# A change to a kernel

A Trainium2 kernel in raw Bass. Each change is traced through the code before it is run; then its result is given, and at the end why.

## The inputs

From the reference program:

~~~python
D_MODEL = 1024
BATCH = 1
SEQ = 1024
DEPTH = 1
PLE_DIM = 256
D_MIX = D_MODEL
GDN_HEADS = 4
GDN_DK = 128
GDN_DV = 128
GDN_QK_W = GDN_HEADS * GDN_DK
GDN_V_W = GDN_HEADS * GDN_DV
GDN_CONV = 4
GDN_CHUNK = 64
CONF_CH = D_MIX - GDN_V_W
CONF_WIDTH = 31
N_GROUPS = 8
EXPERTS_PER_GROUP = 8
N_EXPERTS = N_GROUPS * EXPERTS_PER_GROUP
TOP_K = 2
D_EXPERT = 256
MOE_BLOCK = 128
EPS = 1e-6
IN_COLS = 2 * GDN_QK_W + 2 * GDN_V_W + 2 * GDN_HEADS + 2 * CONF_CH
kernel_name = 'hybrid_gdn_conformer_hmoe_block'
_drawn_inputs = setup_inputs
def setup_inputs(seed: int = 0) -> dict:
    key = jax.random.key(seed)
    ks = jax.random.split(key, 24)
    f32 = jnp.float32
    def nrm(k, shape, scale):
        return jax.random.normal(k, shape, f32) * scale
    def gain(k, shape):
        return 1.0 + 0.05 * jax.random.normal(k, shape, f32)
    dt = jnp.exp(jax.random.uniform(ks[5], (DEPTH, GDN_HEADS), f32, np.log(1e-3), np.log(1e-1)))
    return {
        'x': nrm(ks[0], (BATCH, SEQ, D_MODEL), 1.0),
        'p': nrm(ks[1], (DEPTH, BATCH, SEQ, PLE_DIM), 1.0),
        'g_mix': gain(ks[2], (DEPTH, D_MODEL)),
        'w_in': nrm(ks[3], (DEPTH, D_MODEL, IN_COLS), D_MODEL ** -0.5),
        'w_conv_qkv': nrm(ks[4], (DEPTH, GDN_CONV, 2 * GDN_QK_W + GDN_V_W), GDN_CONV ** -0.5),
        'a_log': jnp.log(jax.random.uniform(ks[6], (DEPTH, GDN_HEADS), f32, 1.0, 16.0)),
        'dt_bias': dt + jnp.log(-jnp.expm1(-dt)),
        'g_gdn_out': gain(ks[7], (DEPTH, GDN_DV)),
        'b_glu': nrm(ks[8], (DEPTH, 2 * CONF_CH), 0.02),
        'w_conv_dw': nrm(ks[9], (DEPTH, CONF_WIDTH, CONF_CH), CONF_WIDTH ** -0.5),
        'b_conv_dw': nrm(ks[10], (DEPTH, CONF_CH), 0.02),
        'ln_conv_g': gain(ks[11], (DEPTH, CONF_CH)),
        'ln_conv_b': nrm(ks[12], (DEPTH, CONF_CH), 0.02),
        'w_out': nrm(ks[13], (DEPTH, D_MIX, D_MODEL), D_MIX ** -0.5),
        'g_moe': gain(ks[14], (DEPTH, D_MODEL)),
        'w_group_router': nrm(ks[15], (DEPTH, D_MODEL, N_GROUPS), D_MODEL ** -0.5),
        'w_expert_router': nrm(ks[16], (DEPTH, D_MODEL, N_EXPERTS), D_MODEL ** -0.5),
        'w_up': nrm(ks[17], (DEPTH, N_EXPERTS, D_MODEL, 2 * D_EXPERT), D_MODEL ** -0.5),
        'w_down': nrm(ks[18], (DEPTH, N_EXPERTS, D_EXPERT, D_MODEL), D_EXPERT ** -0.5),
        'g_ple': gain(ks[19], (DEPTH, D_MODEL)),
        'w_ple_gate': nrm(ks[20], (DEPTH, D_MODEL, D_MODEL), D_MODEL ** -0.5),
        'w_ple_proj': nrm(ks[21], (DEPTH, PLE_DIM, D_MODEL), PLE_DIM ** -0.5),
        'g_final': gain(ks[22], (D_MODEL,)),
    }
def setup_inputs(seed=0):
    import zlib
    import numpy as np
    out = dict(_drawn_inputs(seed))
    spreads = {}
    factors = {'b_glu': 3.714, 'ln_conv_b': 4.496, 'g_ple': 6.908}
    for name, (base, spread) in spreads.items():
        noise = np.random.default_rng([zlib.crc32(name.encode()), seed]).standard_normal(out[name].shape)
        drawn = base * np.exp(spread * noise) if base else spread * noise
        out[name] = __import__('jax').numpy.asarray(drawn.astype(out[name].dtype))
    for name, factor in factors.items():
        out[name] = (out[name] * factor).astype(out[name].dtype)
    return out
~~~

## The kernel

This version passes the check below. Parts that the changes do not touch are left out, as marked.

~~~python
from contextlib import ExitStack
import concourse.bass as bass
from concourse import mybir
P = 128
F32 = mybir.dt.float32
F32R = mybir.dt.float32r
F16 = mybir.dt.float16
BF16 = mybir.dt.bfloat16
I32 = mybir.dt.int32
ALU = mybir.AluOpType
ACT = mybir.ActivationFunctionType
AX = mybir.AxisListType
ds = bass.ds
EPS = 1e-6
NEG = -1.0e30
class Steps:
# ... lines 17 to 26 left out
    def sem_at(self, name, i=0):
        return self.sem, self.base + i * len(self.names) + self.names.index(name) + 1
def hybrid_block_kernel(nc, x, p, g_mix, w_in, w_conv_qkv, a_log, dt_bias, g_gdn_out, b_glu,
                        w_conv_dw, b_conv_dw, ln_conv_g, ln_conv_b, w_out, g_moe, w_group_router,
                        w_expert_router, w_up, w_down, g_ple, w_ple_gate, w_ple_proj, g_final, out):
    T, D = x.shape[1], x.shape[2]
    NT, NJ = T // P, D // P
    H, DK = a_log.shape[1], g_gdn_out.shape[1]
# ... lines 35 to 38 left out
    NC_ = CF // P
# ... lines 40 to 42 left out
    CH = 64
# ... lines 44 to 59 left out
    def mm3(ps, lhs, rhs, first, last):
        for k, (a, b) in enumerate(((0, 0), (0, 1), (1, 0))):
            ins = nc.tensor.matmul(ps, lhs[a], rhs[b], start=first and k == 0, stop=last and k == 2)
        return ins
    with top:
# ... lines 65 to 79 left out
        DW = lambda k, m: vecT[:, 0, ds(k * NC_ + m, 1)]
        CQ = lambda k, m: vecT[:, 1, ds(k * NQ + m, 1)]
        R0 = KQ * NQ
        BGLU = lambda m: vecT[:, 1, ds(R0 + m, 1)]
        BDW = lambda m: vecT[:, 1, ds(R0 + 2 * NC_ + m, 1)]
        LNG = lambda m: vecT[:, 1, ds(R0 + 3 * NC_ + m, 1)]
        LNB = lambda m: vecT[:, 1, ds(R0 + 4 * NC_ + m, 1)]
# ... lines 87 to 92 left out
        a_norm = Steps(sem("act_norm"), ["sq0", "sq1"] + [n for t in range(2, NT) for n in (f"sq{t}", f"hi{t - 2}")] + [f"hi{NT - 2}", f"hi{NT - 1}", "vecs", "w_hi"])
        g_norm = Steps(sem("pool_norm"), ["idz", "id"] + [f"{n}{t}" for t in range(NT) for n in ("ms", "rs")])
# ... lines 95 to 97 left out
        with ExitStack() as c1:
# ... lines 99 to 102 left out
            ss = sb("ss", [P, NT], ctx=c1)
# ... lines 104 to 118 left out
            def _(act):
# ... lines 120 to 127 left out
                def square(t):
                    act.wait_ge(s_x[t], 16)
                    if t:
                        act.wait_ge(*a_norm.sem_at(f"sq{t - 1}"))
                    nc.scalar.activation(junk, xs[:, t, :], ACT.Square, accum_out=ss[:, t:t + 1]).then_inc(*a_norm(f"sq{t}"))
# ... lines 133 to 147 left out
            def _(pool):
# ... lines 149 to 153 left out
                for t in range(NT):
                    pool.wait_ge(*a_norm.sem_at(f"sq{t}"))
                    nc.gpsimd.tensor_scalar(ss[:, t:t + 1], ss[:, t:t + 1], 1.0 / D, EPS, ALU.mult, ALU.add).then_inc(*g_norm(f"ms{t}"))
                    pool.wait_ge(*g_norm.sem_at(f"ms{t}"))
                    nc.gpsimd.tensor_tensor(rs[:, t:t + 1], ss[:, t:t + 1], mh[:, 0:1], ALU.pow).then_inc(*g_norm(f"rs{t}"))
            @blk.vector
            def _(dve):
# ... lines 161 to 174 left out
                def low(t):
                    dve.wait_ge(*a_norm.sem_at(f"hi{t}"))
                    nc.vector.tensor_tensor(n1[1][:, :, t * P:(t + 1) * P], tmp[t % 2],
                                            n1[0][:, :, t * P:(t + 1) * P].bitcast(F32), ALU.subtract).then_inc(*v_norm(f"lo{t}"))
# ... lines 179 to 187 left out
                nc.vector.tensor_tensor(wl[0][:], wraw[0][:], wh[0][:].bitcast(F32), ALU.subtract).then_inc(*v_norm("w_lo"))
# ... lines 189 to 201 left out
        NB = 6
# ... lines 203 to 207 left out
        a_proj = Steps(sem("act_proj"), ["hi1", "hi2", "hi3", "gate0", "gate1", "hi4", "q0", "q1",
                                         "hi5", "k0", "k1", "hi6", "v0", "v1", "z0", "z1"], credit=True)
        v_names = ["lo3", "u0", "u1"]
        tap_names = [f"tap{k}" for k in range(KC)]
        cuts = [0, 7, 14, 21, KC]
        for n in range(4):
            if n:
                v_names.append(f"lo{n + 3}")
            v_names += tap_names[cuts[n]:cuts[n + 1]]
        short = [f"{c}tap{k}" for c in "qkv" for k in range(KQ)]
        v_names += ["csum", "next1"] + short[:2 * KQ] + ["next2"] + short[2 * KQ:]
        v_proj = Steps(sem("dve_proj"), v_names, credit=True)
        p_proj = Steps(sem("pe_proj"), [f"b{n}" for n in range(NB)], credit=True)
        s_pad = sem("s_pad")
        with ExitStack() as c2:
# ... lines 223 to 225 left out
            cin = [sb(f"cin{c}", [P, KQ - 1 + T], ctx=c2) for c in "qkv"]
# ... lines 227 to 232 left out
            def _(sp):
                def load(slot, freed, i, column):
                    sp.wait_ge(*v_proj.sem_at(freed, i))
                    sp.dma_start(wraw[slot][:], w_in_p[:, :, ds(column, P)]).then_inc(s_w[slot], 16)
# ... lines 237 to 247 left out
            def _(act):
                a_proj.give_credit(act)
                with act.Fori(0, NI2) as i:
# ... lines 251 to 254 left out
                    def drain(names, block, c):
# ... lines 256 to 258 left out
                        for h in range(2):
                            nc.scalar.activation(cin["qkv".index(c)][:, KQ - 1 + 512 * h:KQ - 1 + 512 * (h + 1)],
# ... lines 261 to 276 left out
                    for h in range(2):
                        nc.scalar.activation(zT[:, ds(i, 1), 512 * h:512 * (h + 1)], ps_b[2][:, h:h + 1, :],
# ... lines 279 to 282 left out
            def _(dve):
# ... lines 284 to 288 left out
                def low(n, i, name):
                    dve.wait_ge(*a_proj.sem_at(f"hi{n}", i))
                    nc.vector.tensor_tensor(wl[n % 2][:], wraw[n % 2][:], wh[n % 2][:].bitcast(F32),
                                            ALU.subtract).then_inc(*v_proj(name))
# ... lines 293 to 296 left out
                n1_, n2_ = v_names.index("next1"), v_names.index("next2")
                credit(v_names[:n1_])
                low(1, 0, "next1")
                dve.wait_ge(*v_proj.sem_at("next1", -1))
                credit(v_names[n1_ + 1:n2_])
                low(2, 0, "next2")
                dve.wait_ge(*v_proj.sem_at("next2", -1))
                credit(v_names[n2_ + 1:])
                def iteration(i, last=False):
                    def tap(k):
                        dst = convT[:, ds(i, 1), :].squeeze(1) if k % 2 == 0 else odd[:]
# ... lines 308 to 316 left out
                    def short_conv(c):
                        for k in range(KQ):
                            dst = qkvT[:, ds(3 * i + c, 1), :].squeeze(1)
                            src = cin[c][:, k:k + T]
                            if k == 0:
                                dve.wait_ge(*a_proj.sem_at(f"{'qkv'[c]}1", i))
                                ins = nc.vector.tensor_scalar(dst, src, CQ(0, 3 * i + c), None, ALU.mult)
                            else:
                                dve.wait_ge(*v_proj.sem_at(f"{'qkv'[c]}tap{k - 1}", i))
                                ins = nc.vector.scalar_tensor_tensor(dst, src, CQ(k, 3 * i + c), dst, ALU.mult, ALU.add)
                            ins.then_inc(*v_proj(f"{'qkv'[c]}tap{k}"))
# ... lines 328 to 343 left out
                    c = convT[:, ds(i, 1), :].squeeze(1)
# ... lines 345 to 365 left out
            def _(pe):
                p_proj.give_credit(pe)
                drained = [(v_proj, "u1"), (a_proj, "gate1"), (a_proj, "q1"), (a_proj, "k1"), (a_proj, "v1"), (a_proj, "z1")]
                with pe.Fori(0, NI2) as i:
                    for n in range(NB):
# ... lines 371 to 377 left out
                        who, step = drained[(n + 3) % NB]
                        pe.wait_ge(*who.sem_at(step, i - 1 if n < 3 else i))
# ... lines 380 to 386 left out
                for t in range(NT):
                    tok = slice(t * P, (t + 1) * P)
# ... lines 389 to 400 left out
        beta = sb("beta", [P, NT, H], ctx=gdn)
# ... lines 402 to 406 left out
        mhalf = sb("mhalf", [P, 2 * H], ctx=gdn)
        epst = sb("epst", [P, 2 * H], ctx=gdn)
        qscale = sb("qscale", [P, H], ctx=gdn)
        HB = [slice(0, CH), slice(CH, P)]
        s_dec = sem("s_dec")
        HF = [slice(0, 512), slice(512, 1024)]
        p_pre = Steps(sem("pe_pre"), ["sum0", "sum1", "D0", "B0", "E0", "gt0", "small", "D1", "B1", "E1", "var0", "var1",
                                      "D2", "B2", "E2", "D3", "B3", "E3"])
        v_pre = Steps(sem("dve_pre"), ["dev0", "dev1", "y", "ay", "be1", "beta", "ry", "sp", "g", "GT", "BI"]
# ... lines 416 to 422 left out
        with ExitStack() as c3:
# ... lines 424 to 437 left out
            sq = sb("sq", [P, NC_, T], ctx=c3)
# ... lines 439 to 455 left out
            def _(pool):
# ... lines 457 to 463 left out
                for m, v in ((ones, 1.0), (mh2, -0.5), (mhalf, -0.5), (epst, EPS), (qscale, float(DK) ** -0.5), (eye2, 0.0), (tri, 1.0), (ntri, 0.0), (negm, 0.0), (bd, 0.0), (rb[0], 0.0), (rb[1], 0.0)):
                    alone(nc.gpsimd.memset(m[:], v))
                for n, b in enumerate(HB):
# ... lines 467 to 476 left out
                for l in range(6):
                    w = 1 << l
                    nb = CH // (2 * w)
                    for b in HB:
# ... lines 481 to 487 left out
            def _(pe):
# ... lines 489 to 494 left out
                def decays(q):
                    hq = slice(8 * q, 8 * q + 8)
# ... lines 497 to 515 left out
                for n, b in enumerate(HB):
                    nc.tensor.matmul(ps_m[b, 0, :], tri[b, :], gf[b, :], start=True, stop=True)
                    nc.tensor.matmul(ps_m[b, 1, :], ones[b, 0:CH], gf[b, :], start=True, stop=True)
                nc.tensor.matmul(ps_m[:, 2, :], ones[HB[0], :], gf[HB[0], :], start=True, stop=True).then_inc(*p_pre("gt0"))
                pe.wait_ge(*p_pre.sem_at("gt0"))
                nc.tensor.matmul(ps_m[:, 3, :], ones[HB[1], :], gf[HB[1], :], start=True, stop=True).then_inc(*p_pre("small"))
                decays(1)
                for h in range(2):
                    pe.wait_ge(*a_pre.sem_at(f"sq{h}"))
                    for m in range(NC_):
                        last = nc.tensor.matmul(ps_s[h][:], ones[:], sq[:, m, HF[h]], start=m == 0, stop=m == NC_ - 1)
# ... lines 527 to 530 left out
            def _(act):
# ... lines 532 to 538 left out
                for h in range(2):
                    act.wait_ge(*v_pre.sem_at(f"dev{h}"))
                    nc.scalar.activation(sq[:, :, HF[h]], convT[:, :, HF[h]], ACT.Square).then_inc(*a_pre(f"sq{h}"))
                def decays(q):
# ... lines 543 to 545 left out
                    for b in range(2):
                        last = nc.scalar.activation(egt[:, 8 * q:8 * q + 8, HB[b]], ps_E[b][:], ACT.Exp)
# ... lines 548 to 561 left out
            def _(dve):
# ... lines 563 to 578 left out
                nc.vector.reciprocal(beta[:], sm["b1"][:]).then_inc(*v_pre("beta"))
# ... lines 580 to 588 left out
                wide = [P, TH, CH]
                nc.vector.tensor_tensor(GT[:], flat(sm["g"]).unsqueeze(2).to_broadcast(wide),
                                        tri[:].unsqueeze(1).to_broadcast(wide), ALU.mult).then_inc(*v_pre("GT"))
                nc.vector.tensor_tensor(BI[:], flat(beta).unsqueeze(2).to_broadcast(wide),
                                        eye2[:].unsqueeze(1).to_broadcast(wide), ALU.mult).then_inc(*v_pre("BI"))
                def decays(q):
                    dve.wait_ge(*p_pre.sem_at(f"D{q}"))
                    if q >= 2:
                        dve.wait_ge(*a_pre.sem_at(f"di{q - 2}"))
                    nc.vector.tensor_tensor(dm[q % 2][:], ps_D[q % 2][:], negm[:].unsqueeze(1).to_broadcast([P, 8, CH]),
                                            ALU.add).then_inc(*v_pre(f"dm{q}"))
                    dve.wait_ge(*p_pre.sem_at(f"B{q}"))
                    dve.wait_ge(*a_pre.sem_at(f"di{q}"))
                    nc.vector.tensor_tensor(dts[:, 8 * q:8 * q + 8, :], dti[:, 8 * q:8 * q + 8, :], ps_B[:],
                                            ALU.mult).then_inc(*v_pre(f"bs{q}"))
                decays(0)
                decays(1)
                for h in range(2):
                    dve.wait_ge(*p_pre.sem_at(f"var{h}"))
                    nc.vector.tensor_scalar(vr[:, HF[h]], ps_s[h][:], 1.0 / CF, EPS, ALU.mult, ALU.add).then_inc(*v_pre(f"var{h}"))
                dve.wait_ge(*a_pre.sem_at("gtb"))
                nc.vector.tensor_tensor(bege[:], beta[:], sm["gce"][:], ALU.mult).then_inc(*v_pre("bege"))
                nc.vector.tensor_copy(flat(sm["b1"]), ps_m[:, 0, :]).then_inc(*v_pre("gc"))
                dve.wait_ge(*v_pre.sem_at("gc"))
                nc.vector.tensor_tensor(flat(sm["dgc"]), ps_m[:, 1, :], flat(sm["b1"]), ALU.subtract).then_inc(*v_pre("dgc"))
                def inverse(h):
                    dve.wait_ge(*a_pre.sem_at(f"sd{h}"))
                    nc.vector.reciprocal(vr[:, HF[h]], vr[:, HF[h]]).then_inc(*v_pre(f"rc{h}"))
                def normed(h):
                    dve.wait_ge(*v_pre.sem_at(f"rc{h}"))
                    hw = [P, NC_, 512]
                    nc.vector.tensor_tensor(convT[:, :, HF[h]], convT[:, :, HF[h]], vr[:, HF[h]].unsqueeze(1).to_broadcast(hw),
                                            ALU.mult).then_inc(*v_pre(f"nrm{h}"))
                inverse(0)
                decays(2)
                inverse(1)
                normed(0)
                decays(3)
                normed(1)
        G2 = range(2)
        LV = range(1, 6)
        F4 = [P, H, P]
# ... lines 631 to 655 stand in the diff
        for g in G2:
            for b in G2:
                p_names += [f"W{b}{g}", f"dS{b}{g}", f"o{b}{g}"]
        p_names += both(["ty"])
        p_gdn = Steps(sem("pe_gdn"), p_names, credit=True)
        NM = 3
        with ExitStack() as c4:
            def two(name, shape):
                return [sb(f"{name}_{g}", shape, ctx=c4) for g in G2]
            qkvs = two("qkvs", [P, 3 * H, P])
            sqs = [t[:, 0:2 * H] for t in qkvs]
            ssq = two("ssq", [P, 2 * H])
            rr = two("rr", [P, 2 * H])
            so = two("so", [P, H])
            ro = two("ro", [P, H])
            qn, kn, kw, kd, vb = (two(n, F4) for n in ("qn", "kn", "kw", "kd", "vb"))
            knT, qnT, qdT = (two(n, F4) for n in ("knT", "qnT", "qdT"))
# ... lines 673 to 679 stand in the diff
            bank = [[psum(f"ps_g{g}{k}", [P, H, P], ctx=c4) for k in range(4)] for g in G2]
            half = [[b[:].rearrange("p h c -> p (h c)")[:, 0:H * CH].rearrange("p (h c) -> p h c", h=H) for b in bk] for bk in bank]
            s_zero = sem("s_zero")
            assert NC_ == NT // 2
            blk = c4.enter_context(nc.Block())
            def tile_rows(t, i, g):
                return t[:, ds((2 * i + g) * H, H), :]
            @blk.scalar
# ... lines 688 to 700 stand in the diff
                    for g in G2:
                        act.wait_ge(*p_gdn.sem_at(f"tkn{g}", i))
                        nc.scalar.activation(knT[g][:], bank[g][3][:], ACT.Copy).then_inc(*a_gdn(f"knT{g}"))
                    for g in G2:
                        act.wait_ge(*p_gdn.sem_at(f"tqn{g}", i))
                        nc.scalar.activation(qnT[g][:], bank[g][0][:], ACT.Copy).then_inc(*a_gdn(f"qnT{g}"))
                    for l in LV:
                        for g in G2:
                            act.wait_ge(*p_gdn.sem_at(f"U{l}{g}", i))
                            nc.scalar.activation(U[g][:], bank[g][3][:], ACT.Copy).then_inc(*a_gdn(f"U{l}{g}"))
                    for g in G2:
                        act.wait_ge(*p_gdn.sem_at(f"u{g}", i))
                        nc.scalar.activation(us[g][:], bank[g][1][:], ACT.Copy).then_inc(*a_gdn(f"u{g}"))
                    for g in G2:
                        act.wait_ge(*p_gdn.sem_at(f"wT{g}", i))
                        nc.scalar.activation(wT[g][:], bank[g][2][:], ACT.Copy).then_inc(*a_gdn(f"wT{g}"))
                    for g in G2:
                        nc.scalar.activation(zs[g][:], zT[:, :, ds((2 * i + g) * P, P)], ACT.Silu).then_inc(*a_gdn(f"zs{g}"))
                    nc.scalar.activation(convT[:, ds(i, 1), :], convT[:, ds(i, 1), :], ACT.Silu, scale=LNG(i), bias=LNB(i))
                    for g in G2:
                        act.wait_ge(*p_gdn.sem_at(f"o1{g}", i))
                        nc.scalar.activation(sqs[g][:, 0:H, :], bank[g][0][:], ACT.Square, scale=float(DK) ** -0.5).then_inc(*a_gdn(f"sqo{g}"))
            @blk.gpsimd
# ... lines 724 to 736 stand in the diff
                            if l == NM:
                                pool.wait_ge(*v_gdn.sem_at(f"Y0{g}", i))
                            if l >= NM:
                                pool.wait_ge(*p_gdn.sem_at(f"U{l - NM}{g}" if l > NM else f"X0{g}", i))
                            nc.gpsimd.tensor_tensor(ml[g][:, l % NM], LT[g][:], lev[:, l:l + 1, :].to_broadcast(F4), ALU.mult).then_inc(*g_gdn(f"m{l}{g}"))
                    def rows(to, table, name):
                        for g in G2:
                            pool.wait_ge(*v_gdn.sem_at(f"kn{g}", i))
                            nc.gpsimd.tensor_tensor(to[g][:], kn[g][:], table[:, ds(2 * i + g, 1), :].squeeze(1).unsqueeze(2).to_broadcast(F4),
                                                    ALU.mult).then_inc(*g_gdn(f"{name}{g}"))
                    level(0)
                    level(1)
                    level(2)
                    rows(kw, bege, "kw")
                    level(3)
                    rows(kd, edec, "kd")
                    level(4)
                    for g in G2:
                        pool.wait_ge(*a_gdn.sem_at(f"qnT{g}", i))
                        nc.gpsimd.tensor_tensor(qdT[g][:], qnT[g][:], tile_rows(egt, i, g), ALU.mult).then_inc(*g_gdn(f"qd{g}"))
                    level(5)
                    for g in G2:
                        pool.wait_ge(*v_gdn.sem_at(f"so{g}", i))
                        nc.gpsimd.tensor_tensor(so[g][:], so[g][:], epst[:, 0:H], ALU.add).then_inc(*g_gdn(f"mo{g}"))
                        pool.wait_ge(*g_gdn.sem_at(f"mo{g}", i))
                        nc.gpsimd.tensor_tensor(ro[g][:], so[g][:], mhalf[:, 0:H], ALU.pow).then_inc(*g_gdn(f"ro{g}"))
            @blk.vector
            def _(dve):
                def bc(a):
                    return a.unsqueeze(2).to_broadcast(F4)
                nc.vector.memset(S[0][:], 0.0).then_inc(s_zero, 1)
                for g in G2:
                    nc.vector.memset(LT[g][:], 0.0).then_inc(s_zero, 1)
# ... lines 770 to 786 stand in the diff
                            last = nc.vector.tensor_tensor(LT[g][b, :, b], half[g][1][b], tile_rows(dts, i, g)[b], ALU.mult)
                        last.then_inc(*v_gdn(f"LT{g}"))
                    for g in G2:
                        dve.wait_ge(*p_gdn.sem_at(f"QK{g}", i))
                        nc.vector.tensor_tensor(QKT[g][:], half[g][2], tile_rows(dti, i, g), ALU.mult).then_inc(*v_gdn(f"QKT{g}"))
                    for g in G2:
                        dve.wait_ge(*g_gdn.sem_at(f"m0{g}", i))
                        nc.vector.tensor_tensor(Y[g][:], ident[:].unsqueeze(1).to_broadcast(F4), ml[g][:, 0], ALU.subtract).then_inc(*v_gdn(f"Y0{g}"))
                    for g in G2:
                        dve.wait_ge(*p_gdn.sem_at(f"X0{g}", i))
                        nc.vector.tensor_tensor(X[g][:], ident[:].unsqueeze(1).to_broadcast(F4), bank[g][2][:], ALU.subtract).then_inc(*v_gdn(f"X0{g}"))
                    for l in LV:
                        for g in G2:
                            dve.wait_ge(*p_gdn.sem_at(f"Y{l}{g}", i))
                            nc.vector.tensor_tensor(Y[g][:], Y[g][:], bank[g][0][:], ALU.subtract).then_inc(*v_gdn(f"Y{l}{g}"))
                        if l < 5:
                            for g in G2:
# ... lines 804 to 813 stand in the diff
                                                               bank[g][2][:, h], ALU.mult, ALU.add).then_inc(*v_gdn(f"S{h}{b}{g}"))
                    for g in G2:
                        dve.wait_ge(*a_gdn.sem_at(f"sqo{g}", i))
                        nc.vector.tensor_reduce(so[g][:], sqs[g][:, 0:H], axis=AX.X, op=ALU.add).then_inc(*v_gdn(f"so{g}"))
                    for g in G2:
                        dve.wait_ge(*g_gdn.sem_at(f"ro{g}", i))
                        nc.vector.tensor_tensor(qn[g][:], bank[g][0][:], bc(ro[g][:]), ALU.mult).then_inc(*v_gdn(f"on{g}"))
                    for g in G2:
                        dve.wait_ge(*p_gdn.sem_at(f"ty{g}", i))
                        nc.vector.scalar_tensor_tensor(zT[:, :, ds((2 * i + g) * P, P)], bank[g][1][:], GOUT, zs[g][:],
                                                       ALU.mult, ALU.mult).then_inc(*v_gdn(f"y{g}"))
            @blk.tensor
            def _(pe):
                def heads(f):
                    for h in range(H):
                        last = f(h)
                    return last
                def blocks(f):
                    for b in HB:
                        for h in range(H):
                            last = f(b, h)
                    return last
                def mm(out, a, b, start=True, stop=True):
                    return nc.tensor.matmul(out, a, b, start=start, stop=stop)
# ... lines 838 to 844 stand in the diff
                                pe.wait_ge(*v_gdn.sem_at(f"y{g}", i - 1))
                            heads(lambda h: nc.tensor.transpose(bank[g][n][:, h], qkvs[g][:, H * n + h], ident[:])).then_inc(*p_gdn(f"t{c}{g}"))
                    for g in G2:
# ... lines 848 to 853 stand in the diff
                        blocks(lambda b, h: mm(half[g][1][b, h], knT[g][:, h, b], knT[g][:, h, b])).then_inc(*p_gdn(f"A{g}"))
                    for g in G2:
                        pe.wait_ge(*a_gdn.sem_at(f"qnT{g}", i))
                        pe.wait_ge(*v_gdn.sem_at(f"vb{g}", i))
                        blocks(lambda b, h: mm(half[g][2][b, h], knT[g][:, h, b], qnT[g][:, h, b])).then_inc(*p_gdn(f"QK{g}"))
                    for g in G2:
                        pe.wait_ge(*g_gdn.sem_at(f"m0{g}", i))
                        pe.wait_ge(*v_gdn.sem_at(f"QKT{g}", i))
                        heads(lambda h: mm(bank[g][2][:, h], ml[g][:, 0, h], ident[:])).then_inc(*p_gdn(f"X0{g}"))
                    for l in LV:
                        for g in G2:
                            pe.wait_ge(*g_gdn.sem_at(f"m{l}{g}", i))
                            pe.wait_ge(*v_gdn.sem_at(f"X{l - 1}{g}", i))
                            heads(lambda h: mm(bank[g][3][:, h], ml[g][:, l % NM, h], X[g][:, h])).then_inc(*p_gdn(f"U{l}{g}"))
                        for g in G2:
                            if l < 5:
                                pe.wait_ge(*a_gdn.sem_at(f"U{l}{g}", i))
                                heads(lambda h: mm(bank[g][2][:, h], Y[g][:, h], U[g][:, h])).then_inc(*p_gdn(f"X{l}{g}"))
                        for g in G2:
                            pe.wait_ge(*a_gdn.sem_at(f"U{l}{g}", i))
                            heads(lambda h: mm(bank[g][0][:, h], U[g][:, h], Y[g][:, h])).then_inc(*p_gdn(f"Y{l}{g}"))
                    for g in G2:
                        pe.wait_ge(*v_gdn.sem_at(f"Y5{g}", i))
                        heads(lambda h: mm(bank[g][1][:, h], Y[g][:, h], vb[g][:, h])).then_inc(*p_gdn(f"u{g}"))
                    for g in G2:
                        pe.wait_ge(*g_gdn.sem_at(f"kw{g}", i))
                        heads(lambda h: mm(bank[g][2][:, h], kw[g][:, h], Y[g][:, h])).then_inc(*p_gdn(f"wT{g}"))
                    for g in G2:
                        for b in G2:
                            r = HB[b]
                            pe.wait_ge(*a_gdn.sem_at(f"wT{g}", i))
                            if b == 0 and g == 0:
                                pe.wait_ge(*v_gdn.sem_at("S311", i - 1))
                            else:
# ... lines 888 to 897 stand in the diff
                        pe.wait_ge(*v_gdn.sem_at(f"on{g}", i))
                        heads(lambda h: nc.tensor.transpose(bank[g][1][:, h], qn[g][:, h], ident[:])).then_inc(*p_gdn(f"ty{g}"))
        gdn.close()
        NG = w_group_router.shape[2]
        NR = NG + NE
        FE = w_down.shape[2]
        hres = qkvT[:, 0:NT, :]
        xn_rows = nc.dram_tensor("xn_rows", (T, D), F32, kind="Internal").ap()
        route = ExitStack()
        logits = sb("logits", [P, NT, NR], ctx=route)
        gates = sb("gates", [P, NT, 2], ctx=route)
        mh1 = sb("mh1", [P, 1], ctx=route)
        eps1 = sb("eps1", [P, 1], ctx=route)
        def over_tiles(eng, step):
            for g in G2:
                step(g, g, 0, False)
            with eng.Fori(1, NT // 2 - 1) as i:
                for g in G2:
                    step(2 * i + g, g, i, False)
            for g in G2:
                step(NT - 2 + g, g, NT // 2 - 1, g == 1)
        def last_pair(t):
            return isinstance(t, int) and t >= NT - 2
        def early(t, n):
            return isinstance(t, int) and t < n
        def tile(t):
            return hres[:, ds(t, 1), :] if not isinstance(t, int) else hres[:, t:t + 1, :]
        o_mh, o_ml, o_o0, o_o1, o_h0, o_h1, o_sq, o_ms, o_rs = (sem("out_" + n) for n in ("mh", "ml", "o0", "o1", "h0", "h1", "sq", "ms", "rs"))
        o_xn, o_T, o_xT, o_r, o_lg = (sem("out_" + n) for n in ("xn", "T", "xT", "r", "lg"))
        NWO = 4
        s_wo = [sem(f"s_wo{s}") for s in range(NWO)]
        s_wo_hi, s_wo_lo = sem("s_wo_hi"), sem("s_wo_lo")
        s_wr, s_wrp, s_gb = sem("s_wr"), sem("s_wrp"), sem("s_gb")
        s_xr = [sem(f"s_xr{g}") for g in G2]
        s_xn = [sem(f"s_xn{g}") for g in G2]
        s_half = sem("s_half")
        NRP = 96
        with ExitStack() as c5:
            wo = [sb(f"wo_{n}", [P, NJ, D], F32R, c5) for n in ("hi", "lo")]
            wo_raw = [qkvT[:, NT + s, :] for s in range(NWO)]
            mix = [[sb(f"mix_{n}{g}", [P, NJ, P], F32R, c5) for n in ("hi", "lo")] for g in G2]
# ... lines 939 to 951 left out
            def _(sp):
# ... lines 953 to 958 left out
                def step(t, g, i, last):
                    if last_pair(t):
                        sp.wait_ge(o_xn, t + 1)
                    else:
                        wait_alone(sp, o_h1, t + 1)
                        sp.dma_start(xr[g][:], x[0, ds((t + 2) * P, P), :]).then_inc(s_xr[g], 16)
                        wait_alone(sp, o_xn, t + 1)
                    sp.dma_start(xn_rows[ds(t * P, P), :], xn2[g][:]).then_inc(s_xn[g], 16)
                over_tiles(sp, step)
# ... lines 968 to 970 left out
            def _(act):
# ... lines 972 to 975 left out
                def mix_high(t, g):
                    if not early(t, 2):
                        wait_alone(act, o_o1, t - 1)
                    tok = ds(t * P, P)
# ... lines 980 to 991 left out
                def step(t, g, i, last):
# ... lines 993 to 999 left out
                over_tiles(act, step)
                channels(NT - 1)
            @blk.gpsimd
            def _(pool):
# ... lines 1004 to 1007 left out
                def step(t, g, i, last):
# ... lines 1009 to 1011 left out
                    nc.gpsimd.tensor_tensor(r1[g][:], s1[g][:], mh1[:], ALU.pow).then_inc(o_rs, 1)
                over_tiles(pool, step)
            @blk.vector
            def _(dve):
                def mix_low(t, g):
                    dve.wait_ge(o_mh, t + 1)
                    tok = ds(t * P, P)
                    nc.vector.tensor_tensor(mix[g][1][:, 0:H, :], zT[:, :, tok], mix[g][0][:, 0:H, :].bitcast(F32), ALU.subtract)
                    nc.vector.tensor_tensor(mix[g][1][:, H:NJ, :], convT[:, :, tok], mix[g][0][:, H:NJ, :].bitcast(F32),
                                            ALU.subtract).then_inc(o_ml, 1)
                def keep_logits(t):
                    dve.wait_ge(o_r, t + 1)
                    nc.vector.tensor_copy(logits[:, ds(t, 1), :], ps_r[:, 0:NR].unsqueeze(1)).then_inc(o_lg, 1)
                mix_low(0, 0)
                for j in range(NJ):
                    dve.wait_ge(s_wo_hi, j + 1)
                    nc.vector.tensor_tensor(wo[1][:, j, :], wo_raw[j % NWO], wo[0][:, j, :].bitcast(F32), ALU.subtract).then_inc(s_wo_lo, 1)
                dve.wait_ge(s_gb, 16)
                def step(t, g, i, last):
                    def residual(h):
                        dve.wait_ge((o_o0, o_o1)[h], t + 1)
                        nc.vector.tensor_tensor(hres[:, ds(t, 1), HF[h]], ps_o[:, h:h + 1, :], xr[g][:, HF[h]].unsqueeze(1),
# ... lines 1034 to 1047 left out
                over_tiles(dve, step)
                keep_logits(NT - 1)
            @blk.tensor
            def _(pe):
# ... lines 1052 to 1075 left out
                def step(t, g, i, last):
# ... lines 1077 to 1083 left out
                over_tiles(pe, step)
# ... lines 1085 to 1105 left out
        with ExitStack() as c6:
# ... lines 1107 to 1115 left out
            t1 = {n: sb("r1_" + n, [P, NT, 1], ctx=c6) for n in ("gm", "gs", "gw", "gi", "m1", "i1", "m2", "i2", "ex", "dn", "rc")}
# ... lines 1117 to 1160 left out
            def _(dve):
# ... lines 1162 to 1171 left out
                def red(o, a, op):
                    then(nc.vector.tensor_reduce(o, a, axis=AX.X, op=op))
# ... lines 1174 to 1181 left out
                tt(t8["gd"][:], lgG, t1["gm"][:].to_broadcast(W8), ALU.subtract, "gd")
# ... lines 1183 to 1185 left out
                red(t1["m1"][:], t8["ing"][:], ALU.max)
                tt(t8["d"][:], t8["ing"][:], t1["m1"][:].to_broadcast(W8), ALU.subtract)
                first(t8["ing"][:], t1["m1"][:], t8["e1"], t8["c1"], t1["i1"], t8["o1"])
                then(nc.vector.scalar_tensor_tensor(t8["d2"][:], t8["o1"][:], NEG, t8["d"][:], ALU.mult, ALU.add))
                red(t1["m2"][:], t8["d2"][:], ALU.max)
                at["m2"] = done
                first(t8["d2"][:], t1["m2"][:], t8["e2"], t8["c2"], t1["i2"], t8["oh"])
                for k, i_k in enumerate(("i1", "i2")):
# ... lines 1194 to 1222 left out
                tt(ovs[:], cum[:], nex[:], ALU.subtract)
# ... lines 1224 to 1227 left out
                tt(t2["b"][:], t2["a"][:], t2["ev"][:], ALU.subtract)
# ... lines 1229 to 1252 left out
            def _(act):
                act.wait_ge(s_rv, at["gd"])
                nc.scalar.activation(t8["ge"][:], t8["gd"][:], ACT.Exp).then_inc(s_ra, 1)
                act.wait_ge(s_rv, at["m2"])
                nc.scalar.activation(t1["ex"][:], t1["m2"][:], ACT.Exp).then_inc(s_ra, 1)
# ... lines 1258 to 1280 left out
        with ExitStack() as c7:
# ... lines 1282 to 1303 left out
            def store_results(sp, s, row):
                sp.dma_start(y_rows[ds(row, C), :], ye[s]).then_inc(s_sto[s], 16)
# ... lines 1306 to 1324 left out
            def _(sp):
                for j in range(NAHEAD):
                    sp.dma_start(wg_raw[j], wrow(j)).then_inc(s_wg[j], 16)
                with sp.Fori(0, NQ4 - 1) as i:
                    for q in range(NQX):
                        e = NQX * i + q
                        wait_alone(sp, s_d, e + 1)
                        fetch_weights(sp, q, ds(e + NQX, 1))
# ... lines 1333 to 1341 left out
                with sp.If(n_over > 0):
                    with sp.Fori(0, n_over) as k:
                        wait_alone(sp, s_d, NE + k)
                        e = sp.value_load(eov[0:1, ds(k, 1)], min_val=0, max_val=NE - 1)
                        fetch_weights(sp, 0, ds(e, 1))
# ... lines 1347 to 1353 left out
            def _(pool):
                pool.wait_ge(s_clear, 1)
                for q in range(NQX):
                    fetch_tokens(pool, q, slice(q, q + 1), q + 1)
                with pool.Fori(1, NQ4) as i:
                    for q in range(NQX):
                        e = NQX * i + q
                        wait_alone(pool, s_T, e - NQX + 1)
                        fetch_tokens(pool, q, ds(e, 1), e + 1)
                n_over = pool.value_load(nov[0:1, 0:1], min_val=0, max_val=NOV)
                with pool.If(n_over > 0):
                    with pool.Fori(0, n_over) as k:
                        wait_alone(pool, s_T, NE + k)
                        fetch_tokens(pool, 0, ds(NE + k, 1), NE + 1 + k)
# ... lines 1368 to 1410 left out
            def _(dve):
# ... lines 1412 to 1417 left out
                def finish(s, q, e, free):
# ... lines 1419 to 1421 left out
                    nc.vector.tensor_tensor(wdx[s][1][:], wdn[q], wdx[s][0][:].bitcast(F32), ALU.subtract).then_inc(s_wlo, 1)
                    dve.wait_ge(s_hhi, e + 1)
                    nc.vector.tensor_tensor(hx7[s][1][:], hT[s][:], hx7[s][0][:].bitcast(F32), ALU.subtract).then_inc(s_hlo, 1)
# ... lines 1425 to 1486 left out
        f_pp, f_g0, f_g1, f_sg0, f_sg1, f_m0, f_m1, f_h3 = (sem("fin_" + n) for n in ("pp", "g0", "g1", "sg0", "sg1", "m0", "m1", "h3"))
# ... lines 1488 to 1494 left out
        with ExitStack() as c8:
# ... lines 1496 to 1517 left out
            def _(sp):
# ... lines 1519 to 1526 left out
                def step(t, g, i, last):
                    if last_pair(t):
                        sp.wait_ge(f_out, t + 1)
                    else:
                        wait_alone(sp, f_T, t + 1)
                        sp.dma_start(pin[g][:], p[0, 0, ds((t + 2) * P, P), :]).then_inc(s_fp[g], 16)
                        wait_alone(sp, f_out, t + 1)
                    sp.dma_start(out[0, ds(t * P, P), :], ho[g]).then_inc(s_fo[g], 16)
                over_tiles(sp, step)
# ... lines 1536 to 1538 left out
            def _(act):
# ... lines 1540 to 1559 left out
                def step(t, g, i, last):
# ... lines 1561 to 1572 left out
                over_tiles(act, step)
            @blk.gpsimd
            def _(pool):
                def root(t, g, n):
                    ms, rs = (f_msa, f_msb)[n], (f_rsa, f_rsb)[n]
                    pool.wait_ge((f_sqa, f_sqb)[n], t + 1)
                    nc.gpsimd.tensor_tensor(s8[n][g][:], s8[n][g][:], eps1[:], ALU.add).then_inc(ms, 1)
                    pool.wait_ge(ms, t + 1)
                    nc.gpsimd.tensor_tensor(r8[n][g][:], s8[n][g][:], mh1[:], ALU.pow).then_inc(rs, 1)
                def fetch(t, g):
                    if not early(t, 2):
                        wait_alone(pool, f_y2, t - 1)
                    for k, (y, landed) in enumerate(((yy[g], s_fy[g]), (yz[g], s_fz[g]))):
                        nc.gpsimd.tensor_copy(fi[g][k][:], ridx[:, ds(t, 1), k:k + 1].squeeze(1)).then_inc(s_fi, 1)
# ... lines 1587 to 1593 left out
                def step(t, g, i, last):
# ... lines 1595 to 1599 left out
                over_tiles(pool, step)
            @blk.vector
            def _(dve):
                def add_experts(t, g, i):
                    def gate(k):
                        return gates[:, ds(t, 1), k:k + 1].squeeze(1)
# ... lines 1606 to 1613 left out
                def low(t, g):
                    dve.wait_ge(f_hi, t + 1)
                    nc.vector.tensor_tensor(px[g][1][:], pq, px[g][0][:].bitcast(F32), ALU.subtract)
                    nc.vector.tensor_tensor(hx[g][1][:], ps_h[:], hx[g][0][:].bitcast(F32), ALU.subtract).then_inc(f_lo, 1)
                for j in range(NWJ):
# ... lines 1619 to 1621 left out
                    nc.vector.tensor_tensor(wg[1][:, j, :], wg_raw[j % NRAW], wg[0][:, j, :].bitcast(F32), ALU.subtract).then_inc(s_wg_lo, 1)
# ... lines 1623 to 1625 left out
                def step(t, g, i, last):
# ... lines 1627 to 1646 left out
                over_tiles(dve, step)
            @blk.tensor
            def _(pe):
# ... lines 1650 to 1668 left out
                def step(t, g, i, last):
# ... lines 1670 to 1680 left out
                over_tiles(pe, step)
# ... lines 1682 to 1702 left out
~~~

## The check

Each version is built for the chip and then run in the instruction-level simulator with its race detector on. The run must end, and the outputs must be finite and agree with the reference within bounds. A version can fail by a data race, a semaphore race, a deadlock, NaN or inf, wrong values, a read of memory that it has not written, or a refusal by the build. The simulator fills memory that was never written with NaN and refuses most reads of bytes that still belong to an earlier tile. The race detector takes semaphore waits and drains, with what follows from them, as order. Queue order serves between TensorE's matmuls and transposes, except in the row-tile case below; on another engine it does not order a compute instruction's write after an earlier compute instruction's read, whatever the distance. It also counts as data races, when nothing orders them, two engines on one PSUM bank and 32-partition quadrant, reads included; two matmuls from different row tiles of one tiling mode into one bank and quadrant; and two Pool instructions in which different Q7 cores both read or both write the same 16 partitions, the cores being counted from each operand's start partition. A wait on an engine's compute instruction covers its earlier compute instructions. Most reads of SBUF or PSUM bytes last written under another tensor's name are refused, padding included.

## Change 1, to the kernel above

~~~diff
--- before.py
+++ after.py
@@ -631,25 +631,25 @@
         H4 = [P, H, CH]
         def both(names):
             return [f"{n}{g}" for n in names for g in G2]
-        a_names = both(["silq", "silk", "silv", "sqq", "sqk", "knT", "qnT"])
+        a_names = both(["silk", "silq", "silv", "sqk", "sqq", "knT", "qnT"])
         for l in LV:
             a_names += both([f"U{l}"])
         a_names += both(["u", "wT", "zs"]) + ["sqo0", "sqo1"]
         a_gdn = Steps(sem("act_gdn"), a_names, credit=True)
-        v_names = both(["ss", "qn", "kn", "vb", "LT", "QKT", "Y0", "X0"])
+        v_names = both(["ssk", "kn", "ssq", "vb", "qn", "LT", "QKT", "Y0", "X0"])
         for l in LV:
-            v_names += both([f"Y{l}"] + ([f"X{l}"] if l < 5 else []))
+            v_names += both([f"Y{l}"] + ([f"X{l}"] if l < 5 else ["z0"]))
         for g in G2:
             for b in G2:
-                v_names += [f"vn{b}{g}"] + [f"S{h}{b}{g}" for h in range(H)]
+                v_names += [f"vn{b}{g}"] + (both(["z1"]) if b == g == 0 else []) + [f"S{h}{b}{g}" for h in range(H)]
         v_names += both(["so", "on", "y"])
         v_gdn = Steps(sem("dve_gdn"), v_names, credit=True)
-        g_names = [f"{n}{g}" for g in G2 for n in ("ms", "rr", "qs")]
+        g_names = [f"{n}{g}" for g in G2 for n in ("msk", "rrk")] + [f"{n}{g}" for g in G2 for n in ("msq", "rrq", "qs")]
         g_names += both(["m0", "m1", "m2", "kw", "m3", "kd", "m4", "qd", "m5"])
         for g in G2:
             g_names += [f"mo{g}", f"ro{g}"]
         g_gdn = Steps(sem("pool_gdn"), g_names, credit=True)
-        p_names = both(["tq", "tk", "tv", "tkn", "tqn", "A", "QK", "X0"])
+        p_names = both(["tk", "tq", "tv", "tkn", "tqn", "A", "QK", "X0"])
         for l in LV:
             p_names += both([f"U{l}"] + ([f"X{l}"] if l < 5 else []) + [f"Y{l}"])
         p_names += both(["u", "wT"])
@@ -673,7 +673,7 @@
             QKT = two("QKT", H4)
             LT, X, Y, U = (two(n, F4) for n in ("LT", "X", "Y", "U"))
             ml = two("ml", [P, NM, H, P])
-            us, vn = U, X
+            us, vn = U, (X, kw)
             wT = two("wT", F4)
             zs = two("zs", F4)
             S = two("S", F4)
@@ -688,13 +688,15 @@
             def _(act):
                 a_gdn.give_credit(act)
                 with act.Fori(0, NT // 2) as i:
-                    for n, c in enumerate("qkv"):
+                    for c in "kqv":
+                        n = "qkv".index(c)
                         for g in G2:
-                            if n == 0:
+                            if c == "q":
                                 act.wait_ge(*v_gdn.sem_at(f"so{g}", i - 1))
                             nc.scalar.activation(qkvs[g][:, H * n:H * (n + 1), :], qkvT[:, H * n:H * (n + 1), ds((2 * i + g) * P, P)],
                                                  ACT.Silu).then_inc(*a_gdn(f"sil{c}{g}"))
-                    for n, c in enumerate("qk"):
+                    for c in "kq":
+                        n = "qk".index(c)
                         for g in G2:
                             act.wait_ge(*p_gdn.sem_at(f"t{c}{g}", i))
                             nc.scalar.activation(sqs[g][:, H * n:H * (n + 1), :], bank[g][n][:], ACT.Square).then_inc(*a_gdn(f"sq{c}{g}"))
@@ -724,13 +726,15 @@
             def _(pool):
                 g_gdn.give_credit(pool)
                 with pool.Fori(0, NT // 2) as i:
-                    for g in G2:
-                        pool.wait_ge(*v_gdn.sem_at(f"ss{g}", i))
-                        nc.gpsimd.tensor_tensor(ssq[g][:], ssq[g][:], epst[:], ALU.add).then_inc(*g_gdn(f"ms{g}"))
-                        pool.wait_ge(*g_gdn.sem_at(f"ms{g}", i))
-                        nc.gpsimd.tensor_tensor(rr[g][:], ssq[g][:], mhalf[:], ALU.pow).then_inc(*g_gdn(f"rr{g}"))
-                        pool.wait_ge(*g_gdn.sem_at(f"rr{g}", i))
-                        nc.gpsimd.tensor_tensor(rr[g][:, 0:H], rr[g][:, 0:H], qscale[:], ALU.mult).then_inc(*g_gdn(f"qs{g}"))
+                    for c, cols in (("k", slice(H, 2 * H)), ("q", slice(0, H))):
+                        for g in G2:
+                            pool.wait_ge(*v_gdn.sem_at(f"ss{c}{g}", i))
+                            nc.gpsimd.tensor_tensor(ssq[g][:, cols], ssq[g][:, cols], epst[:, cols], ALU.add).then_inc(*g_gdn(f"ms{c}{g}"))
+                            pool.wait_ge(*g_gdn.sem_at(f"ms{c}{g}", i))
+                            nc.gpsimd.tensor_tensor(rr[g][:, cols], ssq[g][:, cols], mhalf[:, cols], ALU.pow).then_inc(*g_gdn(f"rr{c}{g}"))
+                            if c == "q":
+                                pool.wait_ge(*g_gdn.sem_at(f"rrq{g}", i))
+                                nc.gpsimd.tensor_tensor(rr[g][:, cols], rr[g][:, cols], qscale[:], ALU.mult).then_inc(*g_gdn(f"qs{g}"))
                     def level(l):
                         for g in G2:
                             pool.wait_ge(*v_gdn.sem_at(f"LT{g}", i))
@@ -770,17 +774,21 @@
                 dve.wait_ge(s_zero, 3)
                 v_gdn.give_credit(dve)
                 with dve.Fori(0, NT // 2) as i:
-                    for g in G2:
-                        dve.wait_ge(*a_gdn.sem_at(f"sqk{g}", i))
-                        nc.vector.tensor_reduce(ssq[g][:], sqs[g], axis=AX.X, op=ALU.add).then_inc(*v_gdn(f"ss{g}"))
+                    def norms(c, cols):
+                        for g in G2:
+                            dve.wait_ge(*a_gdn.sem_at(f"sq{c}{g}", i))
+                            nc.vector.tensor_reduce(ssq[g][:, cols], sqs[g][:, cols], axis=AX.X, op=ALU.add).then_inc(*v_gdn(f"ss{c}{g}"))
+                    norms("k", slice(H, 2 * H))
+                    for g in G2:
+                        dve.wait_ge(*g_gdn.sem_at(f"rrk{g}", i))
+                        nc.vector.tensor_tensor(kn[g][:], bank[g][1][:], bc(rr[g][:, H:2 * H]), ALU.mult).then_inc(*v_gdn(f"kn{g}"))
+                    norms("q", slice(0, H))
+                    for g in G2:
+                        dve.wait_ge(*p_gdn.sem_at(f"tv{g}", i))
+                        nc.vector.tensor_tensor(vb[g][:], bank[g][2][:], bc(beta[:, ds(2 * i + g, 1), :].squeeze(1)), ALU.mult).then_inc(*v_gdn(f"vb{g}"))
                     for g in G2:
                         dve.wait_ge(*g_gdn.sem_at(f"qs{g}", i))
                         nc.vector.tensor_tensor(qn[g][:], bank[g][0][:], bc(rr[g][:, 0:H]), ALU.mult).then_inc(*v_gdn(f"qn{g}"))
-                    for g in G2:
-                        nc.vector.tensor_tensor(kn[g][:], bank[g][1][:], bc(rr[g][:, H:2 * H]), ALU.mult).then_inc(*v_gdn(f"kn{g}"))
-                    for g in G2:
-                        dve.wait_ge(*p_gdn.sem_at(f"tv{g}", i))
-                        nc.vector.tensor_tensor(vb[g][:], bank[g][2][:], bc(beta[:, ds(2 * i + g, 1), :].squeeze(1)), ALU.mult).then_inc(*v_gdn(f"vb{g}"))
                     for g in G2:
                         dve.wait_ge(*p_gdn.sem_at(f"A{g}", i))
                         for b in HB:
@@ -804,10 +812,15 @@
                                 dve.wait_ge(*p_gdn.sem_at(f"X{l}{g}", i))
                                 nc.vector.tensor_tensor(X[g][:], X[g][:], bank[g][2][:], ALU.subtract).then_inc(*v_gdn(f"X{l}{g}"))
                     for g in G2:
+                        nc.vector.memset(X[g][HB[1]], 0.0).then_inc(*v_gdn(f"z0{g}"))
+                    for g in G2:
                         for b in G2:
                             r = HB[b]
                             dve.wait_ge(*p_gdn.sem_at(f"W{b}{g}", i))
-                            nc.vector.tensor_tensor(vn[g][r], us[g][r], bank[g][3][r], ALU.subtract).then_inc(*v_gdn(f"vn{b}{g}"))
+                            nc.vector.tensor_tensor(vn[b][g][r], us[g][r], bank[g][3][r], ALU.subtract).then_inc(*v_gdn(f"vn{b}{g}"))
+                            if b == g == 0:
+                                for n in G2:
+                                    nc.vector.memset(kw[n][HB[0]], 0.0).then_inc(*v_gdn(f"z1{n}"))
                             dve.wait_ge(*p_gdn.sem_at(f"dS{b}{g}", i))
                             for h in range(H):
                                 nc.vector.scalar_tensor_tensor(S[1 - b][:, h], S[b][:, h], gtb[:, b, ds((2 * i + g) * H + h, 1)],
@@ -838,7 +851,8 @@
                 p_gdn.give_credit(pe)
                 pe.wait_ge(s_zero, 1)
                 with pe.Fori(0, NT // 2) as i:
-                    for n, c in enumerate("qkv"):
+                    for c in "kqv":
+                        n = "qkv".index(c)
                         for g in G2:
                             pe.wait_ge(*a_gdn.sem_at(f"sil{c}{g}", i))
                             if c == "k":
@@ -848,6 +862,7 @@
                         pe.wait_ge(*v_gdn.sem_at(f"kn{g}", i))
                         heads(lambda h: nc.tensor.transpose(bank[g][3][:, h], kn[g][:, h], ident[:])).then_inc(*p_gdn(f"tkn{g}"))
                     for g in G2:
+                        pe.wait_ge(*v_gdn.sem_at(f"qn{g}", i))
                         heads(lambda h: nc.tensor.transpose(bank[g][0][:, h], qn[g][:, h], ident[:])).then_inc(*p_gdn(f"tqn{g}"))
                     for g in G2:
                         pe.wait_ge(*a_gdn.sem_at(f"knT{g}", i))
@@ -888,10 +903,10 @@
                                 pe.wait_ge(*v_gdn.sem_at(f"S3{1 - b}{g if b else g - 1}", i))
                             heads(lambda h: mm(bank[g][3][r, h], wT[g][:, h, r], S[b][:, h])).then_inc(*p_gdn(f"W{b}{g}"))
                             pe.wait_ge(*v_gdn.sem_at(f"vn{b}{g}", i))
-                            heads(lambda h: mm(bank[g][2][:, h], kd[g][r, h], vn[g][r, h])).then_inc(*p_gdn(f"dS{b}{g}"))
+                            heads(lambda h: mm(bank[g][2][:, h], kd[g][:, h], vn[b][g][:, h])).then_inc(*p_gdn(f"dS{b}{g}"))
                             def read_out(h):
                                 mm(bank[g][0][r, h], qdT[g][:, h, r], S[b][:, h], True, False)
-                                return mm(bank[g][0][r, h], QKT[g][r, h], vn[g][r, h], False, True)
+                                return mm(bank[g][0][r, h], QKT[g][:, h], vn[b][g][:, h], False, True)
                             pe.wait_ge(*g_gdn.sem_at(f"qd{g}", i))
                             heads(read_out).then_inc(*p_gdn(f"o{b}{g}"))
                     for g in G2:
~~~

### Trace

1. The diff in order.
- Name lists: `a_names` becomes silk, silq, silv, sqk, sqq; `v_names` becomes ssk, kn, ssq, vb, qn and gains z0, z1; `g_names` is split into k and q parts; `p_names` starts with tk.
- `vn = (X, kw)`: block 0 goes to X and block 1 to kw.
- ACT: Silu and Square take k first; the `so` wait moves from the first Silu to the q one. Buffers qkvs, banks 0 and 1.
- Pool: the norm chain is done by column halves of ssq and rr.
- DVE: `norms` by halves, then the order kn, ssq, vb, qn.
- DVE: memsets of X[g] rows 64..127 (z0) and kw[n] rows 0..63 (z1); `vn[b][g][r]` is written.
- PE: k is transposed first; `qn` wait added before tqn; dS and the second read-out matmul contract over 128 partitions.

2. Do names match issue order?
- DVE names: ssk0, ssk1, kn0, kn1, ssq0, ssq1, vb0, vb1, qn0, qn1, LT. The code issues `norms("k")`, kn, `norms("q")`, vb, qn, LT, each over g. Equal.
- At l=5, `both(["Y5", "z0"])` gives Y50, Y51, z00, z01; the code issues both Y5 subtractions, no X, then both memsets. Equal.
- In the state part: vn00, z10, z11, S000..S300, then vn10. The memsets stand after vn00 and before the S loop. `both` has its own comprehension variable, so g in the outer loop is unharmed. No name repeats.
- Pool: msk0, rrk0, msk1, rrk1, msq0, rrq0, qs0, msq1, rrq1, qs1; the loops issue exactly that.
- ACT: silk, silq, silv, sqk, sqq, each pair over g. PE: tk, tq, tv. Equal. Every wait names a step that still exists: ss{c}, ms{c}, rr{c} and rrq are in the lists.

3. Is there a cycle at the start of a trip? PE tk0 needs silk0 and y0 of i-1 (credit at i=0). ACT sqk needs tk. DVE ssk needs sqk, Pool rrk needs ssk, DVE kn needs rrk. Meanwhile ACT issues sqq after tq, with no need of DVE in this trip; DVE ssq needs sqq; Pool goes from rrk1 to msq0, which needs ssq0; DVE does vb after tv, then qn after qs. PE reaches tkn after tv and waits kn, then qn for tqn. ACT knT follows sqq. Each engine's blocking step needs only steps already reachable. For i=1, i=2 and i=3 silq waits so of i-1, which DVE gives without needing any later ACT trip. No cycle.

4. silk lost its `so` wait. What may it overwrite? It writes `qkvs[g][:, H:2H]`, columns 4..7. Old accesses: PE tk, ACT sqk, DVE ssk. The `so` reduce and the sqo Square touch columns 0..3 only. In trip i ACT waits tkn{g}, PE gave it after waiting kn{g}, and DVE issued kn after ssk and after rrk, which itself needed ssk and thus sqk. So the read and the older ACT write are both ordered before silk of i+1. silq still waits `so`, and silv follows it.

5. PSUM banks at the trip's start. tk writes bank 1, last read by the y step; the wait on y{g} of i-1 stays with c == "k", now first. tq writes bank 0: readers sqo and on precede y. tv writes bank 2: the S updates precede y. Bank 3 for tkn likewise. Within the trip, kn reads bank 1 after rrk, hence after the ACT Square of it. A writes bank 1 after knT, hence after kn. qn reads bank 0 after qs, hence after sqq. tqn writes bank 0: kn no longer implies qn, and the added line `pe.wait_ge(*v_gdn.sem_at(f"qn{g}", i))` supplies that. QK writes bank 2 behind the vb wait. No two engines share a bank unordered.

6. Small buffers.
- ssq k half: DVE writes it in i+1 after having waited ro of i on Pool, which covers rrk. The q half is covered too. Pool's in-place add on one half and a DVE reduce into the other touch different columns.
- rr: Pool rewrites the k half after ssk of i+1, later than the DVE kn read of i. The q half passes msq, rrq, qs, each with a wait.
- kn: rewritten in i+1 after rrk of i+1, which is later on Pool than kw and kd of i; PE's tkn read is covered by ty of i.
- LT: its Pool readers m0..m5 of i are covered by the same wait. qnT: ACT rewrites it behind tqn, behind qn, behind qs of i+1, later on Pool than qd of i.
- Shapes: `sqs[g][:, cols]` is [128,4,128] into [128,4]; epst and mhalf have 8 columns, and qscale has 4. All are legal for their engines; Pool touches SBUF only.

7. Is the memset of X too early? `nc.vector.memset(X[g][HB[1]], 0.0)` follows both Y5 steps. PE's last X reads are U50 and U51, both issued before Y50, and DVE waited Y50 and Y51. A wait on an engine's compute instruction covers its earlier compute instructions. The old X4 write by DVE is ordered through PE: U5 waits X4. Only rows 64..127 are cleared; vn0{g} writes rows 0..63. Together they fill X[g].

8. Is the memset of kw too early for g=1? PE reads kw in wT0 and wT1. The memsets come after DVE waits W00, and PE issues the W loop only after both wT steps. So kw[0] and kw[1] are both free, and the Pool write of kw is ordered through PE's kw wait. vn10 writes kw[0] rows 64..127 and vn11 does so for kw[1]; z10 and z11 cleared rows 0..63 earlier.

9. Do the matmuls see the zeros? dS00 waits vn00, later on DVE than z00. z1 may run beside dS00, but dS00 and o00 read X[0], kd, QKT, not kw. dS10 waits vn10, after z10. dS01 waits vn01, after z01; dS11 waits vn11, after z11. Could kd still be unwritten? PE waited m5{g}, which Pool issues after kw, kd and qd for both g, before reaching this part.

10. Values. dS: kd[:, h] is 128x128, vn 128x128 with 64 zero rows; the sum equals the old 64-row product. Read-out: QKT[:, h] is 128x64 and the output is 64x128 at rows r; shapes agree. The foreign QKT and kd rows are written in full by QKT{g} and the Pool product, so they are finite and times zero add nothing. The first matmul of the pair has K=128 too, so both now use all rows at the same column position; no row-tile mix in bank 0 arises. The Trainium skill's PSUM page says the first matmul's flag clears bits over bank and written quadrants; each head finishes its pair before the next head starts, so no open sum is lost.

11. Next trip's rewrites. DVE rewrites X at X0, and Pool rewrites kw after kn of i+1. Readers dS and o of i precede ty, which DVE waited before y, before kn. The DVE memset and vn writes of kw also precede kn. Both close.

12. Neighbours on DVE. z0 and z1 read nothing, and no DVE instruction reads X or kw before the next trip. The vn inputs are one SBUF tensor and one PSUM tensor in the same rows, so the skill's warning about two SBUF inputs in different quadrants does not apply. No tile is added, so there is no space question. The body of `Steps` is mostly left out, but its `sem_at` line is printed and counts by name index, consistent with step 2.

13. Weighing. No fault was found. The riskiest new access is the clearing of kw[1] rows 0..63 while g=0 is in progress; `dve.wait_ge(*p_gdn.sem_at(f"W{b}{g}", i))` at b=g=0, issued on PE after wT1, closes it. Next is silk without `so`, closed by the tkn wait. The forecast is that the version passes.

Verdict before the run: it passes the check (chance of passing: 92 in 100).

### Result

The version passed the check.

## Why change 1 passed

A near version failed with a data race:

~~~text
RaceCondition: Serialization hazard (Pool instruction with Q7 core 4 writing SBUF partitions 64-79 then Pool instruction with Q7 core 0 writing SBUF partitions 64-79): the earlier instruction is Pool instruction #115 and engine Pool is only synchronized with Pool instructions through #114 when the current instruction issues; two Q7 cores both reading, or both writing, the same 16 SBUF partitions at the same time can corrupt data and hang the Pool engine (seen on trn2 hardware). Make the Pool engine wait for the earlier instruction's completion before it issues the current one.
Earlier instruction:
[cut]
~~~

From that version to this one (the hunks that bear on the fault; 2 others are left out):

~~~diff
--- before.py
+++ after.py
@@ -760,8 +760,4 @@
                         nc.gpsimd.tensor_tensor(qdT[g][:], qnT[g][:], tile_rows(egt, i, g), ALU.mult).then_inc(*g_gdn(f"qd{g}"))
                     level(5)
-                    for n, (t, step) in enumerate(((X, "U5"), (kw, "wT"))):
-                        for g in G2:
-                            pool.wait_ge(*p_gdn.sem_at(f"{step}{g}", i))
-                            nc.gpsimd.memset(t[g][HB[1 - n]], 0.0).then_inc(*g_gdn(f"z{n}{g}"))
                     for g in G2:
                         pool.wait_ge(*v_gdn.sem_at(f"so{g}", i))
@@ -817,8 +813,13 @@
                                 nc.vector.tensor_tensor(X[g][:], X[g][:], bank[g][2][:], ALU.subtract).then_inc(*v_gdn(f"X{l}{g}"))
                     for g in G2:
+                        nc.vector.memset(X[g][HB[1]], 0.0).then_inc(*v_gdn(f"z0{g}"))
+                    for g in G2:
                         for b in G2:
                             r = HB[b]
                             dve.wait_ge(*p_gdn.sem_at(f"W{b}{g}", i))
                             nc.vector.tensor_tensor(vn[b][g][r], us[g][r], bank[g][3][r], ALU.subtract).then_inc(*v_gdn(f"vn{b}{g}"))
+                            if b == g == 0:
+                                for n in G2:
+                                    nc.vector.memset(kw[n][HB[0]], 0.0).then_inc(*v_gdn(f"z1{n}"))
                             dve.wait_ge(*p_gdn.sem_at(f"dS{b}{g}", i))
                             for h in range(H):
~~~

The new zero fills were the easiest place to break. In this version they are `nc.vector.memset(X[g][HB[1]], 0.0)` and `nc.vector.memset(kw[n][HB[0]], 0.0)`.

The near version issued them as `nc.gpsimd.memset(t[g][HB[1 - n]], 0.0)`, right after `level(5)`. The message gives the rule: two Q7 cores may not both write the same 16 partitions without a wait. The cores are counted from the operand's start partition. The last `level(5)` product writes `ml[g][:, l % NM]` from partition 0, so core 4 writes 64-79. The first fill starts at partition 64, so core 0 writes 64-79.

Its wait was U50, and the last Pool step that PE waits for before U50 is m50, so m51 stayed uncovered. This matches "synchronized ... through #114" with #115 outstanding; that #115 is m51 is likely, since the earlier instruction is cut.

On DVE the Q7 rule does not apply. Order against PE comes from the waits on Y50 and Y51, which PE issues after both U5 reads of X. For `kw` it comes from the wait on W00, which PE issues after wT0 and wT1. The products then wait `vn{b}{g}`, which covers the earlier fills.

On a chip. No chip run of this version is shown, and a pass in the simulator leaves that open.

The trace in hindsight. The forecast was right. Steps 7 to 9 decided it: they place the fills after the last PE reads of `X` and `kw`, and before the 128-row products. Step 6 notes that Pool touches SBUF only, but no step maps Q7 cores to start partitions; the passing change adds no Pool operand that starts off partition 0, so nothing was missed in it. Step 2 also relied on the body of `Steps`, mostly left out; the run bears out the name order. The pass also agrees with step 10 on the foreign rows multiplied by zero.

To carry over. When a zero fill of half the partitions that starts at partition 64 is placed on Pool, count the Q7 cores from each operand's start partition, and check that Pool's wait covers the last full-height Pool instruction, not only the one before it.
